# A change to a kernel

A Trainium2 kernel in raw Bass. Each change is traced through the code before it is run; then its result is given, and at the end why.

## The inputs

From the reference program:

~~~python
D_MODEL = 1024
BATCH = 1
SEQ = 256
DEPTH = 2
N_MIXERS = 2
N_A = (DEPTH + 1) // 2
N_B = DEPTH // 2
LRU_WIDTH = D_MODEL
N_LRU_BLOCKS = 4
LRU_BLOCK = LRU_WIDTH // N_LRU_BLOCKS
CONV_WIDTH = 4
LRU_C = 8.0
A_MIN = 0.9
A_MAX = 0.999
HEAD_DIM = 64
N_HEADS = D_MODEL // HEAD_DIM
Q_BLOCK = 128
D_FF = int(math.ceil(8 * D_MODEL / 3 / 256)) * 256
RMS_EPS = 1e-6
DEPTH_2 = 1
MOBA_HEADS = 8
MOBA_HEAD_DIM = 64
MOBA_WIDTH = MOBA_HEADS * MOBA_HEAD_DIM
MOBA_BLOCK = 256
MOBA_TOPK = 3
MOBA_QCHUNK = 128
HGRN_HEADS = 4
HGRN_KDIM = 128
HGRN_VDIM = 128
HGRN_WIDTH = HGRN_HEADS * HGRN_VDIM
HGRN_CHUNK = 64
LOG_DECAY_MASK = -1e4
EXP_CLIP = 30.0
REL_BUCKETS = 32
REL_MAX_DIST = 2048
PLE_DIM = 256
NEG_INF = -1e30
IN_COLS = (MOBA_WIDTH,) * 4 + (HGRN_HEADS * HGRN_KDIM,) * 2 + (HGRN_WIDTH,) * 2 + (D_MODEL,) * 2
IN_WIDTH = sum(IN_COLS)
_drawn_inputs = setup_inputs
def setup_inputs(seed=0):
    out = dict(first_inputs(seed))
    for name, value in second_inputs(seed + 1).items():
        if name != "x":
            out[name + "_2"] = value
    return out
def setup_inputs(seed=0):
    import zlib
    import numpy as np
    out = dict(_drawn_inputs(seed))
    spreads = {}
    factors = {'lru_gate_b': 8.0,
     'q_norm_gain_2': 8.0,
     'k_norm_gain_2': 8.0,
     'hgrn_out_gain_2': 4.085,
     'rel_bias_2': 5.824}
    for name, (base, spread) in spreads.items():
        noise = np.random.default_rng([zlib.crc32(name.encode()), seed]).standard_normal(out[name].shape)
        drawn = base * np.exp(spread * noise) if base else spread * noise
        out[name] = jnp.asarray(drawn.astype(out[name].dtype))
    for name, factor in factors.items():
        out[name] = (out[name] * factor).astype(out[name].dtype)
    return out
~~~

## The kernel

This version passes the check below. Parts that the changes do not touch are left out, as marked.

~~~python
import math
from contextlib import ExitStack
import concourse.bass as bass
from concourse import mybir
F32 = mybir.dt.float32
F32R = mybir.dt.float32r
U32 = mybir.dt.uint32
ALU = mybir.AluOpType
ACT = mybir.ActivationFunctionType
P = 128
S = 256
D = 1024
DT = D // P
FF = 2816
PAIR = 2 * S
CHUNK = 2048
HALF = CHUNK // 2
RAWS = 4
RING = 3
AHEAD = 2
WIDE = 512
# ... lines 22 to 45 left out
ROWS_A = (("mix_norm", 16), ("ffn_norm", 16), ("final_norm", 8), ("b_in", 16), ("conv_w", 32),
# ... lines 47 to 54 left out
N_A = sum(n for _, n in ROWS_A)
N_B = sum(n for _, n in ROWS_B)
# ... lines 57 to 71 left out
def unit_bank(b0, q, a):
    return 4 + a if q == 2 else (b0 + 2 * q + a) % 4
X_BANKS = (6, 7, 4, 5)
# ... lines 75 to 82 stand in the diff
def parts_done(c, n):
    return n if c == 0 else 2 * c + 2 + n
def landed(c):
# ... lines 86 to 97 left out
def build(nc, t, out):
    ctx = ExitStack()
    with ctx:
        def sb(name, shape, dt=F32):
            return ctx.enter_context(nc.sbuf_tensor(name, shape, dt))
        def sem(name):
            return ctx.enter_context(nc.semaphore(name))
        raw = sb("raw", [P, RAWS, CHUNK])
        whi = sb("whi", [P, RING, CHUNK], F32R)
        wlo = sb("wlo", [P, RING, CHUNK], F32R)
        const = sb("const", [P, CONST["suffix"]])
        h = sb("h", [P, 2, D])
        xboth = sb("xboth", [P, 2, DT, S], F32R)
# ... lines 111 to 116 left out
        par = sb("par", [P, N_A + N_B])
# ... lines 118 to 126 left out
        rc = over("rc", 17, [P, 4, PAIR])
# ... lines 128 to 136 left out
        ple_hi = over("ple_hi", 8, [P, 4, WIDE], F32R)
        ple_lo = over("ple_lo", 18, [P, 4, WIDE], F32R)
        p_tok = over("p_tok", 26, [P, 2, S])
        phi = over("phi", 28, [P, 2, S], F32R)
        plo = over("plo", 30, [P, 2, S], F32R)
        ple = [ple_first, over("ple_second", 76, [P, 2, WIDE])]
# ... lines 143 to 202 left out
        mhi = over("mhi", 12, [P, DT, S], F32R)
        mlo = over("mlo", 34, [P, DT, S], F32R)
        bank = [ctx.enter_context(nc.psum_tensor(f"bank{n}", [P, PAIR], F32)) for n in range(8)]
# ... lines 206 to 217 left out
        edge = diag[:, 0, 0:24].rearrange("p (t f) -> p t f", f=DT)
# ... lines 219 to 221 left out
        s_x = [sem(f"x_in{n}") for n in range(2)]
        s_ident, s_gain, s_par, s_const, s_p, s_relb = map(
            sem, ("ident_in", "gain_in", "par_in", "const_in", "p_in", "relb_in"))
        raw_full = [[sem(f"raw_full{n}_{half}") for half in range(2)] for n in range(RAWS)]
        hi_done, lo_dve = map(sem, ("hi_done", "lo_dve"))
        chunk_done = sem("chunk_done")
        banks_read = sem("banks_read")
        gain_t, gain_done, par_t, par_done, bkt_done, bkt_out, bias_in, p_t, p_hi, p_lo = map(
            sem, ("gain_t", "gain_done", "par_t", "par_done", "bkt_done", "bkt_out", "bias_in", "p_t", "p_hi",
                  "p_lo"))
        xt_mm, x_hi, x_lo, sq_ready, ms_ready, sd_ready, rt_ready, tok_ready, mean_ready, rs_ready, h2_ready = map(
# ... lines 233 to 240 stand in the diff
        first_t, first_hi, first_lo = map(sem, ("first_t", "first_hi", "first_lo"))
        w_first = [sem(f"w_first{n}") for n in range(4)]
        bias_rows = sem("bias_rows")
        bias_added = sem("bias_added")
        warm_ready = sem("warm_ready")
        sd_first, rt_first, x_scaled = map(sem, ("sd_first", "rt_first", "x_scaled"))
        s_turned, x_turned = map(sem, ("turned_masks_in", "x_turned"))
        lru_const, gate_mm, gate_read, a_ready, mult_ready, y_ready, y_hi, y_lo = map(
            sem, ("lru_const", "gate_mm", "gate_read", "a_ready", "mult_ready", "y_ready", "y_hi", "y_lo"))
        xt_blocks, xt_pool, xt_act = map(sem, ("xt_blocks", "xt_pool", "xt_act"))
        sig_ready, gt_blocks, gt_turned, gt_moved, g_hi, g_lo, acc_mm, acc_read = map(
            sem, ("sig_ready", "gt_blocks", "gt_turned", "gt_moved", "g_hi", "g_lo", "acc_mm", "acc_read"))
        z_mm, z_read, past_ready, w_ready, w_turned, w_pool, w_act, pv_mm, o_hi, o_lo = map(
            sem, ("z_mm", "z_read", "past_ready", "w_ready", "w_turned", "w_pool", "w_act", "pv_mm", "o_hi", "o_lo"))
        msq, msq_hi, msq_lo, mss, msd, mn_ready, mean_in = map(
            sem, ("msq", "msq_hi", "msq_lo", "mss", "msd", "mn_ready", "mean_in"))
        sc_mm, nm_ready, p_exp, p_ready, p_turned, p_pool, p_act, mpv_mm, mpv_read = map(
            sem, ("sc_mm", "nm_ready", "p_exp", "p_ready", "p_turned", "p_pool", "p_act",
                  "mpv_mm", "mpv_read"))
        gate_sig, ya_ready, ya_hi, ya_lo = map(sem, ("gate_sig", "ya_ready", "ya_hi", "ya_lo"))
        f_in, f_ready, k_sig, lv_sub, lv_exp, lv_ready, lv_mm, lv_read, lv_zero = map(
            sem, ("f_in", "f_ready", "k_sig", "lv_sub", "lv_exp", "lv_ready", "lv_mm", "lv_read", "lv_zero"))
        yo_mm, yo_sq, yo_sq_lo, yo_mean, yo_sd, yo_read, yb_ready, yb_hi, yb_lo = map(
            sem, ("yo_mm", "yo_sq", "yo_sq_lo", "yo_mean", "yo_sd", "yo_read", "yb_ready", "yb_hi", "yb_lo"))
        mt_mm, m_ready, m_hi, m_lo, pg_mm, pg_sig, fin_ready, y_out = map(
            sem, ("mt_mm", "m_ready", "m_hi", "m_lo", "pg_mm", "pg_sig", "fin_ready", "y_out"))
        dve_own, act_own = sem("dve_own"), sem("act_own")
# ... lines 268 to 284 left out
        def _(sp):
            def tiles(c, n):
                return raw[:, c % RAWS, :].rearrange("p (k n) -> p k n", n=n)
            def load(c, dst, src):
                half = dst.shape[1] // 2
                for part in range(2):
                    if c >= RAWS:
                        sp.wait_ge(lo_dve, parts_done(c - RAWS, (part + 1) * parts(c - RAWS) // 2))
                    rows = slice(part * half, (part + 1) * half)
                    sp.dma_start(dst[:, rows], src[:, rows]).then_inc(raw_full[c % RAWS][part], 16)
# ... lines 295 to 298 left out
            def gates(name, n):
                c = STAGES[name][0]
                for g in range(2):
                    sp.wait_ge(lo_dve, parts_done(c - RAWS, (g + 1) * parts(c - RAWS) // 2))
                    sp.dma_start(raw[:, c % RAWS, g * HALF:(g + 1) * HALF].rearrange("p (k n) -> p k n", n=S),
                                 w_gate[n][:, g]).then_inc(raw_full[c % RAWS][g], 16)
            def ffn(layer):
                c0 = STAGES[f"ffn_in{layer}"][0]
                for c in range(2 * FFN_PAIRS):
                    for part in range(2):
                        sp.wait_ge(lo_dve, parts_done(c0 + c - RAWS, part + 1))
                        rows = slice(2 * part, 2 * part + 2)
# ... lines 311 to 327 left out
                for c in range(FFN_PAIRS):
                    for part in range(2):
                        n, k = divmod(4 * c + 2 * part, 2 * FFN_PAIRS)
                        sp.wait_ge(lo_dve, parts_done(c0 + c - RAWS, part + 1))
# ... lines 332 to 338 left out
            for n in range(4):
                sp.dma_start(tiles(0, S)[:, 2 * n:2 * n + 2, :], w_in[4][:, 2 * n:2 * n + 2, :]).then_inc(w_first[n], 16)
            rows = (
# ... lines 342 to 381 left out
            for j in range(3):
                cols = slice(j // 2 * WIDE, (j // 2 + 1) * WIDE)
                sp.wait_ge(fin_ready, j + 1)
                sp.dma_start(out_v[:, j % 2, cols], h[:, j % 2, cols]).then_inc(y_out, 16)
            for half in range(2):
                cols = slice(WIDE + half * S, WIDE + (half + 1) * S)
# ... lines 388 to 390 left out
        @block.tensor
        def _(pe):
            def chunk_ready(i, c):
# ... lines 394 to 400 stand in the diff
                nc.tensor.matmul(dst, wh, lo, start=False, stop=False, skip_group_check=shared)
                return nc.tensor.matmul(dst, wl, hi, start=False, stop=stop, skip_group_check=shared)
            def product_tok(dst, slot, w0, hi, lo, start, stop):
                wh, wl = whi[:, slot, w0:w0 + S], wlo[:, slot, w0:w0 + S]
                nc.tensor.matmul(dst, hi, wh, start=start, stop=False)
                nc.tensor.matmul(dst, lo, wh, start=False, stop=False)
                return nc.tensor.matmul(dst, hi, wl, start=False, stop=stop)
            def columns_part(c, b, hi, lo, k0, k1, ready, count, k_tiles=DT, cols=S):
# ... lines 409 to 411 left out
                for k in range(k0, k1):
                    if k % (k_tiles // parts(c)) == 0:
                        part_ready(c, k // (k_tiles // parts(c)) + 1)
                    if k % 2 == 0:
# ... lines 416 to 422 stand in the diff
                    last.then_inc(chunk_done, 1)
            def columns_planes(c, b):
                for m in range(2):
                    dst = bank[(b + m) % 4]
                    pe.wait_ge(banks_read, b + m + 1)
                    for k in range(DT):
                        if m == 0 and k % (DT // 2) == 0:
                            part_ready(c, k // (DT // 2) + 1)
                        w0 = k * S + m * P
                        nc.tensor.matmul(dst[:, :].rearrange("p (x n) -> p x n", x=2), whi[:, c % RING, w0:w0 + P],
                                         xboth[:, :, k, :], start=k == 0, stop=False, skip_group_check=True)
                        last = nc.tensor.matmul(dst[:, 0:S], wlo[:, c % RING, w0:w0 + P], xhi[:, k, :],
                                                start=False, stop=k == DT - 1, skip_group_check=True)
                last.then_inc(chunk_done, 1)
            def columns_first(c, b, hi, lo, ready, count, k_tiles=DT, cols=S):
                columns_part(c, b, hi, lo, 0, k_tiles, ready, count, k_tiles, cols)
            def columns(i, c, b, hi, lo, k_tiles=DT, cols=S, tok=False, between=None, after=2):
                part_ready(c, 1)
                for q in range(cols // S):
                    pe.wait_ge(banks_read, at(i, 4, b + q + 1))
                    dst = bank[(b + q) % 4]
                    for m in range(2):
                        for k in range(k_tiles):
# ... lines 446 to 451 left out
                            if tok:
                                last = product_tok(d, c % RING, k * cols, hi[:, k, m * P:(m + 1) * P],
                                                   lo[:, k, m * P:(m + 1) * P], **ends)
                            else:
                                last = product(d, c % RING, k * cols + q * S + m * P, hi[:, k, :],
                                               lo[:, k, :], **ends)
                last.then_inc(chunk_done, 1)
            def product_wide(dst, slot, k, hi, lo, start, stop):
                wh, wl = (w[:, slot, k * WIDE:(k + 1) * WIDE] for w in (whi, wlo))
                nc.tensor.matmul(dst, hi, wh, start=start, stop=False)
                nc.tensor.matmul(dst, hi, wl, start=False, stop=False)
# ... lines 463 to 496 left out
            def outputs_wide(name, hi, lo, ready, xn, between={}):
                c0, _, b0 = STAGES[name]
                def part(c, k0, k1):
# ... lines 500 to 505 left out
                    for k in range(k0, k1):
# ... lines 507 to 511 left out
                        for a in range(2):
                            last = product_wide(bank[(b0 + 2 * n + a) % 4][:, :], (c0 + c) % RING, k,
                                                hi[:, kk, a * P:(a + 1) * P], lo[:, kk, a * P:(a + 1) * P],
                                                kk == 0, kk == DT - 1)
# ... lines 516 to 532 left out
                pe.wait_ge(ready, count)
                transposes(xn, 2)
                transposes(xn, 3)
# ... lines 536 to 543 stand in the diff
                            pe.wait_ge(x_scaled, 2 * a + f0 // WIDE + 1)
                        last = nc.tensor.transpose(bank[FIRST_BANKS[j][m]][:, m * S + a * P:m * S + (a + 1) * P],
                                                   scaled[:, a, f0:f0 + P], ident)
                        if a and j == 0 and m == 0:
                            last.then_inc(first_t, 1)
                    if a:
                        last.then_inc(chunk_done, 1)
            def p_transposes():
                pe.wait_ge(s_p, 16)
                for m in range(2):
                    for a in range(2):
# ... lines 555 to 570 stand in the diff
            p_transposes()
# ... lines 572 to 585 stand in the diff
                nc.tensor.transpose(bank[5][:, N_A:N_A + N_B], prow[0:N_B, 1, :], ident[0:N_B, 0:N_B])\
                    .then_inc(par_t, 1)
            def gates(name, n0):
                c = STAGES[name][0]
                chunk_ready(None, c)
                for q in range(4):
# ... lines 592 to 596 left out
                    for m in range(2):
                        for k in range(2):
                            last = product(bank[4 + q][:, m * S:(m + 1) * S], c % RING,
                                           (2 * q + k) * S + m * P, rchi[:, 2 * n + k, :],
# ... lines 601 to 607 stand in the diff
            columns_part(c0, b0, xhi, xlo, 2, 4, x_lo, 0)
            parameters()
            columns_part(c0, b0, xhi, xlo, 4, DT, x_lo, 0)
# ... lines 611 to 614 left out
            pe.wait_ge(ple_act, 3)
# ... lines 616 to 623 left out
            def ffn(layer):
                c0, _, b0 = STAGES[f"ffn_in{layer}"]
                xn = 1 + 2 * layer
                for p, (q, r) in enumerate(IN_ORDER):
# ... lines 628 to 631 left out
                    for k in range(4):
# ... lines 633 to 637 left out
                        for a in range(2):
                            last = product_wide(bank[unit_bank(b0, q, a)][:, :], (c0 + p) % RING, k,
                                                xhi[:, kk, a * P:(a + 1) * P], xlo[:, kk, a * P:(a + 1) * P],
                                                kk == 0, kk == DT - 1)
# ... lines 642 to 755 left out
            def level(j):
# ... lines 757 to 765 left out
                for n in range(HGRN_HEADS):
# ... lines 767 to 775 left out
                    else:
                        late = q[:, n * S:(n + 1) * S].rearrange("p (b t) -> p b t", t=2 * m)[:, :, m:]
# ... lines 778 to 868 left out
            def gate_part(c, a, k0, k1):
                n, r = OUT_ORDER[c]
                for k in range(k0, k1):
# ... lines 872 to 874 left out
                    last = product_wide(bank[(b0 + 2 * n + a) % 4][:, :], (c0 + c) % RING, k,
                                        xhi[:, kk, a * P:(a + 1) * P], xlo[:, kk, a * P:(a + 1) * P],
                                        kk == 0, kk == DT - 1)
                return last
            def gate_half(c, half):
                dst = bank[6 + half][:, 0:S]
                for k in range(4):
                    kk = 4 * OUT_ORDER[c][1] + k
                    xh, xl = xhi[:, kk, P:], xlo[:, kk, P:]
                    wh, wl = (w[:, (c0 + c) % RING, k * WIDE + half * S:k * WIDE + (half + 1) * S] for w in (whi, wlo))
                    nc.tensor.matmul(dst, xh, wh, start=kk == 0, stop=False)
                    nc.tensor.matmul(dst, xh, wl, start=False, stop=False)
                    last = nc.tensor.matmul(dst, xl, wh, start=False, stop=kk == DT - 1)
                return last
            for c in range(4):
# ... lines 890 to 902 left out
                        last.then_inc(pg_mm, 1)
                last.then_inc(chunk_done, 1)
                if c == 0:
# ... lines 906 to 911 stand in the diff
                nc.gpsimd.tensor_copy(bucket_bias[:, first:end], relb[:, b:b + 1].broadcast_to([8, end - first]))
            nc.gpsimd.tensor_copy(bucket_bias[:, S - 16:S], relb[:, 0:16][:, ::-1]).then_inc(bkt_done, 1)
            pool.wait_ge(hi_done, parts_done(6, 2))
            for c in (7, 8, 9):
                pool.wait_ge(chunk_done, c - RING + 5)
                for n in range(2):
                    part = slice(n * HALF, (n + 1) * HALF)
                    pool.wait_ge(raw_full[c % RAWS][n], landed(c))
                    nc.gpsimd.tensor_copy(whi[:, c % RING, part], raw[:, c % RAWS, part]).then_inc(hi_done, 1)
            def x_moves(xn, half):
                pool.wait_ge(xt_blocks, XT_BLOCKS[xn, half])
                for i in range(2):
                    rows = slice(32 * i, 32 * i + 32)
                    for f in range(4):
                        dst = x_part[xn % 2][32 * f:32 * f + 32].rearrange("p k (a n) -> p k a n", n=P)
                        last = nc.gpsimd.tensor_copy(dst[:, :, :, rows], x_blocks[xn % 2][rows, :, f])
# ... lines 928 to 949 left out
            for layer in range(2):
                x_moves(1 + 2 * layer, 1)
                for q in range(FFN_PAIRS):
# ... lines 953 to 955 left out
                    for i in range(2):
                        rows = slice(32 * i, 32 * i + 32)
# ... lines 958 to 982 left out
        def _(act):
# ... lines 984 to 988 left out
            def split_part(c, n):
                width = CHUNK // parts(c)
                part = slice(n * width, (n + 1) * width)
                if c == 0:
                    act.wait_ge(w_first[n], 16)
                else:
                    act.wait_ge(raw_full[c % RAWS][n], landed(c))
                nc.scalar.activation(whi[:, c % RING, part], raw[:, c % RAWS, part], ACT.Copy).then_inc(hi_done, 1)
            def split(c):
                if c >= RING:
                    act.wait_ge(chunk_done, c - RING + 5)
# ... lines 1000 to 1011 left out
            def x_moves(xn, half):
                act.wait_ge(xt_blocks, XT_BLOCKS[xn, half])
                for i in range(2, 4):
                    rows = slice(32 * i, 32 * i + 32)
# ... lines 1016 to 1019 left out
            def norm_hi(xn, j):
# ... lines 1021 to 1032 left out
                else:
                    src = [bank[FIRST_BANKS[j][m] if xn == 0 else X_BANKS[j]] for m in range(2)]
# ... lines 1035 to 1061 left out
            act.dma_start(const[:, 0:P], t["consts"][:, 0:P]).then_inc(s_ident, 16)
            act.dma_start(prow[0:16, 0, :], t["mix_norm"].rearrange("l (t p) -> (l t) p", p=P))\
                .then_inc(s_gain, 16)
# ... lines 1065 to 1075 stand in the diff
                .then_inc(sd_first, 1)
            act.wait_ge(s_x[1], 16)
            act.wait_ge(sq_ready, 1)
            nc.scalar.activation(sq[:, :], h[:, 1, :], ACT.Square, accum_out=stat[:, 1:2]).then_inc(sq_ready, 1)
            act.wait_ge(sq_ready, 2)
            act.sem_inc(sq_ready, 1)
            act.sem_inc(sq_ready, 1)
            nc.scalar.activation(stat[:, 7:8], stat[:, 1:2], ACT.Sqrt, scale=1.0 / D, bias=eps).then_inc(sd_ready, 1)
            split_part(0, 0)
# ... lines 1085 to 1098 stand in the diff
            def decay_constants():
                nc.scalar.preload_act_table_set("natural_log_exp_and_others")
                link(nc.scalar.activation(sp_a, par[:, COL["lam"]:COL["lam"] + 8], ACT.Abs))
                link(nc.scalar.activation(sp_a, sp_a, ACT.Exp, scale=-1.0))
                nc.scalar.activation(lb_b, lb_a, ACT.Exp)
                nc.scalar.activation(sp_a, sp_a, ACT.Ln, bias=1.0).then_inc(sp_abs, 1)
            def last_tap(j):
                act.wait_ge(chunk_done, STAGES["rec"][0] + j + 5)
# ... lines 1107 to 1113 stand in the diff
            def rec_hi(j):
                act.wait_ge(banks_read, STAGES["rec"][2] + j + 5)
                nc.scalar.activation(pair(rchi, j), rc[:, j, :], ACT.Copy).then_inc(rc_hi, 1)
            def gate_sigmoids(name, n0):
                for q in range(4):
# ... lines 1119 to 1123 left out
                    for m in range(2):
                        cols = slice(m * S, (m + 1) * S)
                        f = COL["gate_b"] + DT * (q // 2) + 2 * n + m
                        ins = nc.scalar.activation((rg, ig)[q // 2][:, n, cols], bank[4 + q][:, cols],
                                                   ACT.Sigmoid, bias=par[:, f:f + 1])
                    ins.then_inc(gate_read, 1)
            def gate_decay(n0):
                act.wait_ge(lru_const, 1)
                act.wait_ge(gate_read, 2 * n0 + 4)
                for f in range(2 * n0, 2 * n0 + 4):
                    cols = slice(f % 2 * S, (f % 2 + 1) * S)
                    nc.scalar.activation(av[:, f // 2, cols], rg[:, f // 2, cols], ACT.Exp,
                                         scale=nc8[:, f:f + 1]).then_inc(a_ready, 1)
                for f in range(2 * n0, 2 * n0 + 4):
                    cols = slice(f % 2 * S, (f % 2 + 1) * S)
# ... lines 1139 to 1146 left out
            def branch_gelu(c, j):
                act.wait_ge(chunk_done, c + 5)
                for m in range(2):
                    cols = slice(m * S, (m + 1) * S)
                    f = COL["b_in"] + 2 * j + m
                    ins = nc.scalar.activation(gel[:, j, cols], bank[j][:, cols], ACT.Gelu_apprx_tanh,
                                               bias=par[:, f:f + 1])
                ins.then_inc(banks_read, 1)
            def y_hi_of(n):
                act.wait_ge(y_ready, n + 1)
                nc.scalar.activation(pair(yhi, n), rc[:, n, :], ACT.Copy).then_inc(y_hi, 1)
# ... lines 1158 to 1186 left out
            act.wait_ge(hi_done, parts_done(9, 2))
# ... lines 1188 to 1206 left out
            act.wait_ge(chunk_done, c0 + 2 + AHEAD - RING + 5)
# ... lines 1208 to 1212 left out
            def ffn(layer):
# ... lines 1214 to 1224 left out
                def gate_hi(q):
# ... lines 1226 to 1228 left out
                    for i in range(2, 4):
                        rows = slice(32 * i, 32 * i + 32)
# ... lines 1231 to 1238 left out
                for p in range(2 * FFN_PAIRS):
# ... lines 1240 to 1243 left out
                    if p == 1:
                        act.wait_ge(chunk_done, c0 + p + AHEAD - RING + 5)
# ... lines 1246 to 1380 left out
            def moba_exp(g):
                act.wait_ge(nm_ready, g + 1)
                for n in range(4):
                    for m, (s0, s1) in enumerate(((P, 384), (0, P))):
                        col = 2 * n + m
# ... lines 1386 to 1518 left out
        def _(dve):
# ... lines 1520 to 1526 left out
            def split_part(c, n):
                width = CHUNK // parts(c)
                part = slice(n * width, (n + 1) * width)
                dve.wait_ge(hi_done, parts_done(c, n + 1))
                nc.vector.tensor_tensor(wlo[:, c % RING, part], raw[:, c % RAWS, part],
                                        whi[:, c % RING, part].bitcast(F32), ALU.subtract).then_inc(lo_dve, 1)
# ... lines 1533 to 1542 left out
            def col(name, n=0):
                return par[:, COL[name] + n:COL[name] + n + 1]
            def norm_lo(xn, j):
# ... lines 1546 to 1554 left out
                if xn == 5:
                    nc.vector.tensor_tensor(pair(xlo, j), src[0][:, :], pair(xhi, j).bitcast(F32),
                                            ALU.subtract).then_inc(x_lo, 1)
# ... lines 1558 to 1604 left out
            def x_turn(xn, half):
                cols = slice(half * WIDE, (half + 1) * WIDE)
# ... lines 1607 to 1632 left out
            def scale_tokens(a):
                for half in range(2):
                    cols = slice(half * WIDE, (half + 1) * WIDE)
                    nc.vector.tensor_scalar(scaled[:, a, cols], h[:, a, cols], tok(0, a), None, ALU.mult).then_inc(x_scaled, 1)
            nc.vector.memset(eps, EPS)
# ... lines 1638 to 1667 stand in the diff
                dve.wait_ge(x_lo, j + 1)
                dve.sem_inc(banks_read, 1)
            split(1)
            dve.wait_ge(par_t, 1)
            link(nc.vector.tensor_copy(par[:, 16:], bank[5][:, 16:N_A + N_B]))
            link(nc.vector.tensor_tensor(lb_a, par[:, COL["lb"]:COL["lb"] + 4],
                                         par[:, COL["lb"]:COL["lb"] + 4], ALU.subtract))
            b_rec = par[:, COL["b_in"] + DT:COL["b_in"] + 2 * DT]
            taps = [par[:, COL["conv_w"] + n * DT:COL["conv_w"] + (n + 1) * DT] for n in range(4)]
# ... lines 1677 to 1685 left out
            link(nc.vector.tensor_tensor(conv_bias, conv_bias, par[:, COL["conv_b"]:COL["conv_b"] + DT],
                                         ALU.add))
            nc.vector.tensor_scalar(q_gain, col("q_gain"), 0.125, None, ALU.mult).then_inc(par_done, 1)
            split(2)
            def lru_constants():
                lam = par[:, COL["lam"]:COL["lam"] + 8]
# ... lines 1692 to 1696 left out
            def bound_constants():
                link(nc.vector.reciprocal(lb_a, lb_b))
                link(nc.vector.tensor_tensor(lb_a, lb_a, lb_b, ALU.mult))
                link(nc.vector.tensor_tensor(lbv, lb_a, lb_a, ALU.subtract))
                nc.vector.tensor_scalar(omlb, lbv, -1.0, 1.0, ALU.mult, ALU.add)
            def convolve(j):
                dve.wait_ge(chunk_done, STAGES["rec"][0] + j + 5)
                dve.wait_ge(tap_ready, j + 1)
                first = rc[:, j, :].rearrange("p (m n) -> p m n", m=2)[:, :, 0:3]
                before = [mark(nc.vector.tensor_tensor(
                    first, first, edge[:, :, 2 * j:2 * j + 2].rearrange("p t f -> p f t"), ALU.add))] * 2
                for tap in (2, 1, 0):
                    marks = []
                    for m in range(2):
                        f = 2 * j + m
                        late = 3 - tap
# ... lines 1713 to 1719 stand in the diff
                        else:
                            marks.append(mark(ins))
                    before = marks
                dve.wait_ge(dve_own, marks[0])
            def conv_lo(j):
                dve.wait_ge(rc_hi, j + 1)
                nc.vector.tensor_tensor(pair(rclo, j), rc[:, j, :], pair(rchi, j).bitcast(F32),
                                        ALU.subtract).then_inc(rc_lo, 1)
            def gated_input(n):
                dve.wait_ge(gate_read, 4 * (n // 2) + 3 + n % 2)
                link(nc.vector.tensor_tensor(ig[:, n, :], ig[:, n, :], rc[:, n, :], ALU.mult))
# ... lines 1731 to 1734 left out
            def split_alone(c, *halves):
                dve.wait_ge(chunk_done, c - RING + 5)
                for n in halves or range(2):
                    part = slice(n * HALF, (n + 1) * HALF)
                    dve.wait_ge(raw_full[c % RAWS][n], landed(c))
                    nc.vector.tensor_copy(whi[:, c % RING, part], raw[:, c % RAWS, part]).then_inc(hi_done, 1)
                    split_part(c, n)
            def scan(n):
                dve.wait_ge(mult_ready, n + 1)
                link(nc.vector.tensor_tensor(rg[:, n, :], rg[:, n, :], ig[:, n, :], ALU.mult))
                for m in range(2):
                    cols = slice(m * S, (m + 1) * S)
# ... lines 1747 to 1749 left out
            def output(n):
                dve.wait_ge(banks_read, STAGES["branch_a"][2] + n + 5)
                nc.vector.tensor_tensor(rc[:, n, :], gel[:, n, :], ig[:, n, :], ALU.mult).then_inc(y_ready, 1)
            def output_lo(n):
                dve.wait_ge(y_hi, n + 1)
                nc.vector.tensor_tensor(pair(ylo, n), rc[:, n, :], pair(yhi, n).bitcast(F32),
                                        ALU.subtract).then_inc(y_lo, 1)
# ... lines 1757 to 1813 left out
            def ffn(layer):
# ... lines 1815 to 1849 left out
                def gate_lo(q):
                    dve.wait_ge(g_hi, FFN_PAIRS * layer + q + 1)
                    nc.vector.tensor_tensor(glo[:, q, :], turned[q % 2].rearrange("p m n -> p (m n)"), ghi[:, q, :].bitcast(F32),
                                            ALU.subtract).then_inc(g_lo, 1)
# ... lines 1854 to 1926 left out
            def outputs(g):
                dve.wait_ge(o_hi, g + 1)
                nc.vector.tensor_tensor(olo[:, g, :], bank[4][:, :], ohi[:, g, :].bitcast(F32),
                                        ALU.subtract).then_inc(o_lo, 1)
# ... lines 1931 to 1990 left out
            def head_square_lo(kind):
                dve.wait_ge(msq_hi, kind + 1)
                nc.vector.tensor_tensor(square_lo[kind][:, :], (e_even, qe)[kind][:, :],
                                        square_hi[kind][:, :].bitcast(F32), ALU.subtract).then_inc(msq_lo, 1)
# ... lines 1995 to 2053 left out
            def level_start(j):
# ... lines 2055 to 2060 left out
                nc.vector.tensor_tensor(e[:, :].rearrange("p (b t) -> p b t", t=2 * m), v, mid,
                                        ALU.subtract).then_inc(lv_sub, 1)
            def level_factors(j):
# ... lines 2064 to 2067 left out
                if LEVELS[j] == P:
                    def half(x, a):
                        return x.rearrange("p (h a n) -> p h a n", a=2, n=P)[:, :, a, :]
                    pairs = [(half(qe[:, :], 1), half(whole(qb), 1), half(e[:, :], 1)),
                             (half(ke[:, :], 0), half(whole(kb), 0), half(e[:, :], 0))]
                else:
                    m = LEVELS[j]
                    def late(x):
# ... lines 2076 to 2079 left out
                    pairs = [(late(qe[:, :]), late(whole(qb)), late(e[:, :]))]
                    for dst, tokens in ((both[:, :, :, 0:m], slice(0, P)), (both[:, :, :, m:], slice(S - 1, P - 1, -1))):
                        rows = slice(0, m) if tokens.step is None else slice(m, 2 * m)
# ... lines 2083 to 2113 left out
            for c in range(24):
# ... lines 2115 to 2194 left out
                if c == 23:
                    for n in range(2):
                        dve.wait_ge(ya_ready, n + 1)
                        dve.wait_ge(ya_hi, n + 1)
                        nc.vector.tensor_tensor(pair(yalo, n), ya[:, n, :], pair(yahi, n).bitcast(F32),
                                                ALU.subtract).then_inc(ya_lo, 1)
# ... lines 2201 to 2203 left out
            for n in range(2):
                cols = slice(n * PAIR, (n + 1) * PAIR)
                dve.wait_ge(yo_sq, 2 * n + 2)
                nc.vector.tensor_tensor(out_sq_lo[:, cols], e_even[:, cols], out_sq_hi[:, cols].bitcast(F32),
                                        ALU.subtract).then_inc(yo_sq_lo, 1)
# ... lines 2209 to 2228 left out
            for n in range(2):
# ... lines 2230 to 2232 left out
                nc.vector.tensor_tensor(pair(yblo, n), ke[:, cols], pair(ybhi, n).bitcast(F32),
                                        ALU.subtract).then_inc(yb_lo, 1)
# ... lines 2235 to 2237 left out
            def mixed_lo(n):
                dve.wait_ge(m_hi, n + 1)
                nc.vector.tensor_tensor(pair(mlo, n), bank[4 + n][:, :], pair(mhi, n).bitcast(F32),
                                        ALU.subtract).then_inc(m_lo, 1)
# ... lines 2242 to 2288 left out
def constants():
# ... lines 2290 to 2305 left out
    for n, m in enumerate(LEVELS[1:-1]):
        late = np.arange(P)[np.arange(P) // m % 2 == 1][None, :]
# ... lines 2308 to 2335 left out
~~~

## The check

Each version is built for the chip and then run in the instruction-level simulator with its race detector on. The run must end, and the outputs must be finite and agree with the reference within bounds. A version can fail by a data race, a semaphore race, a deadlock, NaN or inf, wrong values, a read of memory that it has not written, or a refusal by the build. The simulator fills memory that was never written with NaN and refuses most reads of bytes that still belong to an earlier tile. The race detector takes semaphore waits and drains, with what follows from them, as order. Queue order serves between TensorE's matmuls and transposes, except in the row-tile case below; on another engine it does not order a compute instruction's write after an earlier compute instruction's read, whatever the distance. It also counts as data races, when nothing orders them, two engines on one PSUM bank and 32-partition quadrant, reads included; two matmuls from different row tiles of one tiling mode into one bank and quadrant; and two Pool instructions in which different Q7 cores both read or both write the same 16 partitions, the cores being counted from each operand's start partition. A wait on an engine's compute instruction covers its earlier compute instructions. Most reads of SBUF or PSUM bytes last written under another tensor's name are refused, padding included.

## Change 1, to the kernel above

~~~diff
--- before.py
+++ after.py
@@ -75,8 +75,9 @@
 XT_BLOCKS = {(1, 1): 1, (2, 0): 2, (3, 1): 3, (4, 0): 4}
 XT_BANKS = {key: n + 1 for n, key in enumerate(
     (xn, j) for xn in range(1, 6) for j in range(4) if (xn, j // 2) not in XT_BLOCKS)}
-FIRST_BANKS = ((5, 7), (1, 1), (2, 2), (3, 3))
-PLE_BANKS = ((4, 6), (0, 4))
+FIRST_BANKS = ((5, 3), (1, 1), (2, 2), (6, 6))
+PLE_BANKS = ((4, 6), (7, 0))
+REC_BANKS = (4, 1, 2, 3)
 ACC_BANKS = ((6, 7), (4, 5))
 def parts(c):
     return 4 if c == 0 else 2
@@ -233,8 +234,8 @@
             sem, ("xt_mm", "x_hi", "x_lo", "sq_ready", "ms_ready", "sd_ready", "rt_ready", "tok_ready",
                   "mean_ready", "rs_ready", "h2_ready"))
         s_ple = [sem(f"ple_in{n}") for n in range(2)]
-        ple_hi_done, ple_lo_done, ple_mm, ple_read, ple_act = map(
-            sem, ("ple_hi_done", "ple_lo_done", "ple_mm", "ple_read", "ple_act"))
+        ple_hi_done, ple_lo_done, ple_mm, ple_read, ple_act, lo_first = map(
+            sem, ("ple_hi_done", "ple_lo_done", "ple_mm", "ple_read", "ple_act", "lo_first"))
         bout_in, fgain_in, hg_ready = map(sem, ("bout_in", "fgain_in", "hg_ready"))
         sp_abs, tap_ready, rc_hi, rc_lo, sq_dve = map(
             sem, ("sp_abs", "tap_ready", "rc_hi", "rc_lo", "sq_dve"))
@@ -394,7 +395,10 @@
                 part_ready(c, parts(c))
             def part_ready(c, n):
                 pe.wait_ge(hi_done, parts_done(c, n))
-                pe.wait_ge(lo_dve, parts_done(c, n))
+                if c == 0 and n == 1:
+                    pe.wait_ge(lo_first, 1)
+                else:
+                    pe.wait_ge(lo_dve, parts_done(c, n))
             def product(dst, slot, w0, hi, lo, start, stop, shared=False):
                 wh, wl = whi[:, slot, w0:w0 + P], wlo[:, slot, w0:w0 + P]
                 nc.tensor.matmul(dst, wh, hi, start=start, stop=False, skip_group_check=shared)
@@ -416,7 +420,7 @@
                         pe.wait_ge(ready, count + k // 2 + 1)
                     for q in range(cols // S):
                         for m in range(2):
-                            last = product(bank[(b + q) % 4][:, m * S:(m + 1) * S], c % RING,
+                            last = product(bank[(b + q) % 4 if c else REC_BANKS[0]][:, m * S:(m + 1) * S], c % RING,
                                            k * cols + q * S + m * P, hi[:, k, :], lo[:, k, :],
                                            k == 0 and m == 0, k == k_tiles - 1, True)
                 if k1 == k_tiles:
@@ -536,8 +540,10 @@
             def keep_clock(n):
                 for _ in range(n):
                     nc.tensor.matmul(bank[5][:, 0:P], rs[:, 0:P], rs[:, 0:P], start=True, stop=True)
-            def first_transposes(a):
-                for j in range(4):
+            def first_transposes(a, *pairs):
+                for j in pairs:
+                    if j == 3 and a == 0:
+                        pe.wait_ge(ple_act, 1)
                     for m in range(2):
                         f0 = (2 * j + m) * P
                         if f0 % WIDE == 0:
@@ -555,16 +561,31 @@
                         last = nc.tensor.transpose(bank[1][:, m * S + a * P:m * S + (a + 1) * P],
                                                    p_tok[:, a, m * P:(m + 1) * P], ident)
                 last.then_inc(p_t, 1)
-            def ple_products(n, *tiles):
+            def ple_products(n, k, x, w, tiles=(0, 1), start=False, stop=False):
+                for a in tiles:
+                    last = nc.tensor.matmul(bank[PLE_BANKS[n][a]][:, :], x[:, k, a * P:(a + 1) * P], w[:, 2 * n + k, :],
+                                            start=start, stop=stop)
+                return last
+            def ple_first_half():
+                pe.wait_ge(p_hi, 1)
                 for k in range(2):
-                    pe.wait_ge(ple_lo_done, 2 * n + k + 1)
-                    wh, wl = ple_hi[:, 2 * n + k, :], ple_lo[:, 2 * n + k, :]
-                    for a in tiles:
-                        dst, rows = bank[PLE_BANKS[n][a]][:, :], slice(a * P, (a + 1) * P)
-                        nc.tensor.matmul(dst, phi[:, k, rows], wh, start=k == 0, stop=False)
-                        nc.tensor.matmul(dst, phi[:, k, rows], wl, start=False, stop=False)
-                        last = nc.tensor.matmul(dst, plo[:, k, rows], wh, start=False, stop=k == 1)
+                    pe.wait_ge(ple_hi_done, k + 1)
+                    ple_products(0, k, phi, ple_hi, start=k == 0)
+                pe.wait_ge(p_lo, 1)
+                for k in range(2):
+                    ple_products(0, k, plo, ple_hi)
+                for k in range(2):
+                    pe.wait_ge(ple_lo_done, k + 1)
+                    last = ple_products(0, k, phi, ple_lo, stop=k == 1)
                 last.then_inc(ple_mm, 1)
+            def ple_second_half(k, tiles):
+                pe.wait_ge(ple_hi_done, 3 + k)
+                ple_products(1, k, phi, ple_hi, tiles, start=k == 0)
+                ple_products(1, k, plo, ple_hi, tiles)
+                pe.wait_ge(ple_lo_done, 3 + k)
+                last = ple_products(1, k, phi, ple_lo, tiles, stop=k == 1)
+                if k:
+                    last.then_inc(ple_mm, 1)
             pe.wait_ge(warm_ready, 1)
             keep_clock(7)
             pe.wait_ge(s_ident, 16)
@@ -572,14 +593,15 @@
             pe.wait_ge(s_gain, 16)
             nc.tensor.transpose(bank[2][:, 0:16], prow[0:16, 0, :], ident[0:16, 0:16]).then_inc(gain_t, 1)
             keep_clock(3)
-            pe.wait_ge(p_lo, 1)
-            ple_products(0, 0, 1)
-            ple_products(1, 0)
+            ple_first_half()
+            ple_second_half(0, (0, 1))
             pe.wait_ge(gain_done, 1)
-            first_transposes(0)
-            first_transposes(1)
-            pe.wait_ge(ple_read, 1)
-            ple_products(1, 1)
+            first_transposes(0, 0, 1, 2)
+            ple_second_half(1, (0,))
+            first_transposes(1, 0, 1, 2)
+            first_transposes(0, 3)
+            first_transposes(1, 3)
+            ple_second_half(1, (1,))
             def parameters():
                 pe.wait_ge(s_par, 16 * 14)
                 nc.tensor.transpose(bank[5][:, 0:N_A], prow[0:N_A, 0, :], ident[0:N_A, 0:N_A])
@@ -601,7 +623,7 @@
                                            rclo[:, 2 * n + k, :], k == 0, k == 1)
                     last.then_inc(gate_mm if q < 3 else chunk_done, 1)
             c0, _, b0 = STAGES["rec"]
-            pe.wait_ge(ple_act, 1)
+            pe.wait_ge(ple_read, 1)
             columns_part(c0, b0, xhi, xlo, 0, 1, first_lo, 0)
             pe.wait_ge(x_lo, 1)
             columns_part(c0, b0, xhi, xlo, 1, 2, x_lo, 0)
@@ -906,6 +928,9 @@
                     late_transposes(5, banks_read, b0 + 4)
         @block.gpsimd
         def _(pool):
+            pool.wait_ge(hi_done, 1)
+            nc.gpsimd.tensor_tensor(wlo[:, 0, 0:CHUNK // 4], raw[:, 0, 0:CHUNK // 4], whi[:, 0, 0:CHUNK // 4].bitcast(F32),
+                                    ALU.subtract).then_inc(lo_first, 1)
             pool.wait_ge(s_relb, 16)
             nc.gpsimd.memset(bucket_bias[:, S:], MASKED)
             for b, first, end in bucket_runs():
@@ -1065,11 +1090,14 @@
             nc.scalar.preload_act_table_set("sqrt_and_others")
             act.wait_ge(p_t, 1)
             nc.scalar.activation(phi[:, :, :].rearrange("p a n -> p (a n)"), bank[1][:, :], ACT.Copy).then_inc(p_hi, 1)
-            for n in range(4):
+            def ple_split(n):
                 act.wait_ge(s_ple[n // 2], 16)
                 nc.scalar.activation(ple_hi[:, n, :], ple_raw[:, n, :], ACT.Copy).then_inc(ple_hi_done, 1)
+            for n in range(3):
+                ple_split(n)
             act.wait_ge(s_x[0], 16)
             nc.scalar.activation(sq[:, 0:WIDE], h[:, 0, 0:WIDE], ACT.Square, accum_out=stat[:, 0:1]).then_inc(sq_ready, 1)
+            ple_split(3)
             act.wait_ge(ms_ready, 1)
             act.wait_ge(sq_dve, 1)
             nc.scalar.activation(stat[:, 6:7], stat[:, 2:3], ACT.Sqrt, scale=1.0 / D, bias=stat[:, 4:5])\
@@ -1085,14 +1113,14 @@
             def ple_copy(n, a, count):
                 act.wait_ge(ple_mm, count)
                 nc.scalar.activation(ple[n][:, a, :], bank[PLE_BANKS[n][a]][:, :], ACT.Copy).then_inc(ple_act, 1)
-            ple_copy(1, 0, 2)
+            ple_copy(0, 1, 1)
             act.wait_ge(gain_done, 1)
             for j in range(4):
                 norm_hi(0, j)
                 if j < 3:
                     split_part(0, j + 1)
             split(1)
-            ple_copy(0, 1, 1)
+            ple_copy(1, 0, 2)
             ple_copy(1, 1, 3)
             split(2)
             act.wait_ge(par_done, 1)
@@ -1107,7 +1135,7 @@
                 for m in range(2):
                     f = 2 * j + m
                     tap = COL["conv_w"] + 3 * DT + f
-                    ins = nc.scalar.activation(rc[:, j, m * S:(m + 1) * S], bank[j][:, m * S:(m + 1) * S],
+                    ins = nc.scalar.activation(rc[:, j, m * S:(m + 1) * S], bank[REC_BANKS[j]][:, m * S:(m + 1) * S],
                                                ACT.Identity, bias=conv_bias[:, f:f + 1],
                                                scale=par[:, tap:tap + 1])
                 ins.then_inc(tap_ready, 1)
@@ -1638,30 +1666,36 @@
             nc.vector.memset(rs[:, 0:P], 1.0).then_inc(warm_ready, 1)
             dve.wait_ge(p_hi, 1)
             nc.vector.tensor_tensor(whole(plo), bank[1][:, :], whole(phi).bitcast(F32), ALU.subtract).then_inc(p_lo, 1)
-            for n in range(4):
+            def ple_split(n):
                 dve.wait_ge(ple_hi_done, n + 1)
                 nc.vector.tensor_tensor(ple_lo[:, n, :], ple_raw[:, n, :], ple_hi[:, n, :].bitcast(F32), ALU.subtract)\
                     .then_inc(ple_lo_done, 1)
+            ple_split(0)
+            ple_split(1)
+            dve.wait_ge(gain_t, 1)
+            nc.vector.tensor_copy(par[:, 0:16], bank[2][:, 0:16]).then_inc(gain_done, 1)
             dve.wait_ge(s_x[0], 16)
             nc.vector.tensor_tensor_reduce(out=xg[:, 0, :], in0=h[:, 0, WIDE:], in1=h[:, 0, WIDE:], scale=1.0, scalar=0.0,
                                            op0=ALU.mult, op1=ALU.add, accum_out=stat[:, 2:3]).then_inc(sq_dve, 1)
             dve.wait_ge(sq_ready, 1)
             nc.vector.tensor_scalar(stat[:, 4:5], stat[:, 0:1], 1.0 / D, EPS, ALU.mult, ALU.add).then_inc(ms_ready, 1)
+            ple_split(2)
             dve.wait_ge(sd_first, 1)
             nc.vector.reciprocal(stat[:, 8:9], stat[:, 6:7]).then_inc(rt_first, 1)
             dve.wait_ge(rt_first, 1)
             scale_tokens(0)
-            dve.wait_ge(gain_t, 1)
-            nc.vector.tensor_copy(par[:, 0:16], bank[2][:, 0:16]).then_inc(gain_done, 1)
-            dve.wait_ge(ple_mm, 1)
-            nc.vector.tensor_copy(ple[0][:, 0, :], bank[PLE_BANKS[0][0]][:, :]).then_inc(ple_read, 1)
+            ple_split(3)
             dve.wait_ge(sd_ready, 1)
             nc.vector.reciprocal(stat[:, 9:10], stat[:, 7:8]).then_inc(rt_ready, 1)
             dve.wait_ge(rt_ready, 1)
             scale_tokens(1)
-            split_part(0, 0)
+            dve.wait_ge(ple_mm, 1)
+            nc.vector.tensor_copy(ple[0][:, 0, :], bank[PLE_BANKS[0][0]][:, :]).then_inc(ple_read, 1)
             dve.wait_ge(gain_done, 1)
             for j in range(4):
+                if j == 1:
+                    dve.wait_ge(lo_first, 1)
+                    dve.sem_inc(lo_dve, 1)
                 norm_lo(0, j)
                 if j < 3:
                     split_part(0, j + 1)
@@ -1713,7 +1747,7 @@
                         dst = rc[:, j, m * S + late:(m + 1) * S]
                         dve.wait_ge(dve_own, before[m])
                         ins = nc.vector.scalar_tensor_tensor(
-                            out=dst, in0=bank[j][:, m * S:(m + 1) * S - late], scalar=col("conv_w", tap * DT + f),
+                            out=dst, in0=bank[REC_BANKS[j]][:, m * S:(m + 1) * S - late], scalar=col("conv_w", tap * DT + f),
                             in1=dst, op0=ALU.mult, op1=ALU.add)
                         if tap == 0 and m == 1:
                             ins.then_inc(banks_read, 1)
~~~

### Trace

1. Hunks in order.
- Bank tables: `FIRST_BANKS` becomes ((5,3),(1,1),(2,2),(6,6)), `PLE_BANKS` ((4,6),(7,0)), and `REC_BANKS` (4,1,2,3) is new.
- New semaphore `lo_first`.
- `part_ready(0, 1)` waits for `lo_first` in place of `lo_dve`.
- `columns_part` sends chunk 0 to bank 4.
- `first_transposes(a, *pairs)` gets a `ple_act` wait at a=0, j=3.
- The PLE products are split into first and second halves, and the PE order changes.
- Before `rec`, the PE waits for `ple_read` instead of `ple_act`.
- Pool subtracts the first quarter of chunk 0 into `wlo`.
- ACT moves `ple_split(3)` and reorders the PLE copies; `last_tap` uses `REC_BANKS`.
- DVE moves PLE splits 2 and 3, the gain copy and the bank 4 copy, replaces `split_part(0, 0)` by `sem_inc(lo_dve)`, and `convolve` uses `REC_BANKS`.

2. Early banks on PE. Bank 1 holds the p transposes. ACT reads it for `p_hi` and DVE for `p_lo`. `ple_first_half` waits for both, so the j=1 transposes may overwrite bank 1. Bank 2 holds the gains; `pe.wait_ge(gain_done, 1)` stands before `first_transposes(0, 0, 1, 2)`. `keep_clock` writes bank 5 on the same engine. Banks 3, 7 and 0 have no earlier user in the printed code. All of these are ordered.

3. Bank 6. It is `PLE_BANKS[0][1]`, read by ACT in `ple_copy(0, 1, 1)`, the first increment of `ple_act`. The j=3, a=0 transposes wait for `ple_act` 1. The a=1 ones follow in PE order. No overlap is left.

4. PLE accumulation. First half, k=0: start on banks 4 and 6; then k=1, then `plo` at k=0,1, then `ple_lo` at k=0,1, with stop on the last. That is six products per bank. Second half, k=0: start on banks 7 and 0, three products each. Then k=1 on bank 7, and later on bank 0. Could the transposes between them clear the open groups? The Trainium skill's PSUM page says that a start clears only the written bank and quadrants; the transposes use banks 5, 3, 1, 2 and 6. Both groups survive.

5. `ple_mm` reaches 1 after the first half, 2 after `ple_second_half(1, (0,))`, and 3 after `(1, (1,))`. The copies wait for 1 (bank 6), 2 (bank 7), 3 (bank 0), and DVE for 1 (bank 4). Every count matches its bank. The sum and the operand order also match: `ple_hi_done` and `ple_lo_done` are awaited at 1, 2, 3, 4 before index 0, 1, 2, 3 is read. `plo` is already covered by `p_lo`.

6. The norm of x. For j=0 the two banks are 5 and 3. `first_t` fires after bank 5, a=1, m=0; PE then writes bank 3, a different bank. `chunk_done` increments at a=1 for j=0,1,2 and then at `first_transposes(1, 3)`, so 1, 2, 3, 4 still name j=0..3. `x_scaled` is awaited at f0=0 and f0=512, that is at j=0 and j=2. j=3 begins at f0=768 with its half already awaited at j=2, for both values of a.

7. `rec` banks. Chunk 0 writes bank 4, whose PLE result DVE reads; `pe.wait_ge(ple_read, 1)` precedes it. Chunks 1..3 use (b+q)%4 = 1, 2, 3, which equals `REC_BANKS[1:]`. Bank 3 now holds the second half of x tile pair 0. `banks_read` 4 follows `x_lo` 4, later than `x_lo` 1, so that read is over. Bank 1 and bank 2 keep their old meaning. `last_tap` and `convolve` read bank 4 for j=0.

8. Banks after `rec`. Gates write banks 4..7. Does q=0 overwrite bank 4 too soon? It needs `rchi`, which `rec_hi(0)` makes after `banks_read` 5, the end of `convolve(0)`, and that waited for `tap_ready` 1. Bank 7 and bank 0 were read by ACT, and `pe.wait_ge(ple_act, 3)` stands ahead. A later product into bank 0 waiting for `banks_read` 5 also follows `last_tap(0)`, which ACT issues after `ple_copy(1, 1, 3)`. Bank 6 is last read for `x_lo` 4, awaited at k=6. Bank 5 is used by `parameters()` after `x_lo` 1. These reads are all closed by waits.

9. Pool subtraction. `pool.wait_ge(hi_done, 1)`: the first increment is ACT's `split_part(0, 0)`, which waited for `w_first[0]`, so `raw` and `whi` columns 0..511 are ready. All operands are in SBUF and no PSUM is touched. PE reads this part of `wlo` after `lo_first` 1. The following memset targets another buffer.

10. `lo_dve` counts. At j=0, `split_part(0, 1)` adds one. At j=1, after `lo_first`, `sem_inc` adds one. Then parts 2 and 3 make 3 and 4. Could the sequencer increment meet a wait intended for part 1? Value 1 has no waiter now, because `part_ready(0, 1)` was the one. Value 2 needs both increments: part 2's subtraction is behind `split_part(0, 1)` in DVE's strict FIFO. SP's reload of `raw` slot 0 waits for 2 and 4, so Pool's read is covered through the DVE wait. Later chunks keep their totals.

11. Cycles. ACT needs `ms_ready` and `sq_dve`; DVE reaches them after splits 0 and 1, `gain_t`, and `sq_ready` 1. DVE split 2 needs `ple_hi_done` 3, issued before the Square. DVE split 3 needs 4, issued after the Square without a DVE dependency. PE needs `ple_act` 1; ACT needs only `ple_mm` 1 and `w_first[0]` before it. DVE's `ple_mm` 1 needs splits 0 and 1 only. PE's second half at k=1 needs split 3, issued after `scale_tokens(0)`, which needs no PE result. No cycle shows. Pool now starts after `hi_done` 1; nothing printed ahead of that point needs Pool.

12. Overlays. DVE `ple_split(3)` now reads `ple_raw` after `scale_tokens(0)` writes `scaled`, and `ple_split(2)` after the reduction writes `xg`. In the old order `xg` was written with no wait covering the reads of `ple_raw`, so an overlap there would have raced already. `scaled` was written after `rt_first`, so an overlap with `ple_raw` would have been permitted. The placements of `scaled`, `ple_raw` and `ple_first` are left out; no printed line shows a conflict. `scaled` cannot overlap `ple_hi`, `phi` or `plo`, which PE read after the scaling before the change as well.

13. Weighing. Banks, accumulation groups, counts and queues all close. The riskiest new access is Pool's write of `wlo` with the reordered `lo_dve` increment, closed by `dve.wait_ge(lo_first, 1)` and the PE wait for `lo_first`. The remaining doubt is the hidden placement of overlaid buffers. The forecast is a pass.

Verdict before the run: it passes the check (chance of passing: 80 in 100).

### Result

The version passed the check. It also gave the right result on a Trainium2 chip.

## Why change 1 passed

A near version failed with a semaphore race:

~~~text
SemaphoreRace: DVE (I-7907) increments semaphore 117:lo_dve from 1 to 2 and is not ordered after PE (I-892)'s wait for it >= 1, which can be met by Pool (I-5886) (incremented it to 1) and also by this update: on hardware the wait may pass after either.
~~~

From that version to this one:

~~~diff
--- before.py
+++ after.py
@@ -235,6 +235,6 @@
                   "mean_ready", "rs_ready", "h2_ready"))
         s_ple = [sem(f"ple_in{n}") for n in range(2)]
-        ple_hi_done, ple_lo_done, ple_mm, ple_read, ple_act = map(
-            sem, ("ple_hi_done", "ple_lo_done", "ple_mm", "ple_read", "ple_act"))
+        ple_hi_done, ple_lo_done, ple_mm, ple_read, ple_act, lo_first = map(
+            sem, ("ple_hi_done", "ple_lo_done", "ple_mm", "ple_read", "ple_act", "lo_first"))
         bout_in, fgain_in, hg_ready = map(sem, ("bout_in", "fgain_in", "hg_ready"))
         sp_abs, tap_ready, rc_hi, rc_lo, sq_dve = map(
@@ -396,5 +396,8 @@
             def part_ready(c, n):
                 pe.wait_ge(hi_done, parts_done(c, n))
-                pe.wait_ge(lo_dve, parts_done(c, n))
+                if c == 0 and n == 1:
+                    pe.wait_ge(lo_first, 1)
+                else:
+                    pe.wait_ge(lo_dve, parts_done(c, n))
             def product(dst, slot, w0, hi, lo, start, stop, shared=False):
                 wh, wl = whi[:, slot, w0:w0 + P], wlo[:, slot, w0:w0 + P]
@@ -928,5 +931,5 @@
             pool.wait_ge(hi_done, 1)
             nc.gpsimd.tensor_tensor(wlo[:, 0, 0:CHUNK // 4], raw[:, 0, 0:CHUNK // 4], whi[:, 0, 0:CHUNK // 4].bitcast(F32),
-                                    ALU.subtract).then_inc(lo_dve, 1)
+                                    ALU.subtract).then_inc(lo_first, 1)
             pool.wait_ge(s_relb, 16)
             nc.gpsimd.memset(bucket_bias[:, S:], MASKED)
@@ -1692,5 +1695,6 @@
             for j in range(4):
                 if j == 1:
-                    dve.wait_ge(lo_dve, 1)
+                    dve.wait_ge(lo_first, 1)
+                    dve.sem_inc(lo_dve, 1)
                 norm_lo(0, j)
                 if j < 3:
~~~

The place most easily broken is the count of `lo_dve`, because the first quarter of chunk 0's `wlo` moves from DVE to Pool. DVE issues `split_part(0, 1)` at j=0, before it waits for Pool.

In the near version Pool incremented `lo_dve` itself, and PE waited for `lo_dve` 1 before reading that quarter. The message names this: PE's wait "can be met by Pool" and also by DVE's update. The DVE instruction is `split_part(0, 1)`, DVE's first increment of `lo_dve`, so PE could pass with Pool's quarter unwritten. The near version's outcome on a chip is not run.

Here Pool increments `lo_first`, and `if c == 0 and n == 1: pe.wait_ge(lo_first, 1)` gives PE a value that Pool alone can produce. DVE adds Pool's share only after its own `dve.wait_ge(lo_first, 1)`, through `dve.sem_inc(lo_dve, 1)`. The chunk's total stays 4, and value 2 needs both DVE's quarter and that `sem_inc`. SP's reload waits at 2 and 4 therefore cover Pool's read of `raw` too. Before change 1, all four increments came from DVE in order.

The deciding rule, that a wait must not be satisfiable by an unordered other increment, comes from the message.

The trace in hindsight. Step 10 decided it: value 1 has no waiter, value 2 needs both increments, and the total is 4.

Step 11 is false in "ACT needs only `ple_mm` 1 and `w_first[0]`": before `ple_copy(0, 1, 1)` ACT's queue also waits for `p_t`, `s_ple`, `s_x`, `ms_ready`, `sq_dve` and `sq_ready`. Its `scale_tokens(0)` "needs no PE result" holds for the arithmetic, but that DVE queue first passes `gain_t`, which PE signals before `ple_first_half()`. Its "DVE's `ple_mm` 1 needs splits 0 and 1 only" is false too: `ple_first_half()` also waits for `p_hi` and `p_lo`, and PE's queue before it waits for `warm_ready`, `s_ident`, `s_p` and `s_gain`. No cycle follows.

Steps 7 and 8 rested on the left-out value of `rec`'s base bank and the left-out call order of `last_tap`. Step 12 rested on left-out overlay placements; the result settles that doubt for the simulator, and the separate correct chip run agrees.

To carry over. When one part of a counted sequence moves to another engine, check every threshold of the shared semaphore for a wait that either engine's unordered increment can meet. Give the moved part its own semaphore, or order the increments, before trusting that the totals agree.
